# A change to a kernel

A Trainium2 kernel in raw Bass. Each change is traced through the code before it is run; then its result is given, and at the end why.

## The inputs

From the reference program:

~~~python
D_MODEL = 1024
BATCH = 1
SEQ = 128
DEPTH = 2
DEC_BATCH = 1
DEC_SEQ = 256
PAST_LEN = 128
GRID_W = 64
HEAD_DIM = 64
D_ATT = D_MODEL // 2
D_CMLP = D_MODEL // 4
D_CONV = D_MODEL - D_ATT - D_CMLP
D_MIX = D_ATT + D_CMLP + D_CONV
H_ATT = D_ATT // HEAD_DIM
H_CMLP = D_CMLP // HEAD_DIM
CHUNK = 128
CONV_W = 3
NA_KH = 8
NA_KW = 16
NA_QB = 16
NA_KB = 32
D_IN = 3 * D_ATT + 2 * D_CMLP + 3 * D_CONV
D_FF = 2816
N_EXPERTS = 8
TOP_K = 2
N_MOD = 6
EPS = 1e-6
NEG_INF = -1e30
N_DENSE = (DEPTH + 1) // 2
N_MOE = DEPTH // 2
kernel_name = "hybrid_natten_gmlp_shortconv_dit_step"
_drawn_inputs = setup_inputs
def setup_inputs(seed: int = 0) -> dict:
    key = jax.random.key(seed)
    ks = jax.random.split(key, 24)
    nrm = lambda k, shape, s: jax.random.normal(k, shape, jnp.float32) * s
    cache_shape = (DEC_BATCH, DEPTH, PAST_LEN, H_ATT, HEAD_DIM)
    return {
        'x_prompt': nrm(ks[0], (BATCH, SEQ, D_MODEL), 1.0),
        'x_sample': nrm(ks[1], (DEC_BATCH, DEC_SEQ, D_MODEL), 1.0),
        'cache_k': nrm(ks[2], cache_shape, 1.0),
        'cache_v': nrm(ks[3], cache_shape, 1.0),
        'c': nrm(ks[4], (DEC_BATCH, D_MODEL), 1.0),
        'c_ctx': nrm(ks[5], (D_MODEL,), 1.0),
        'w_ada': nrm(ks[6], (DEPTH, D_MODEL, N_MOD * D_MODEL), 0.5 * D_MODEL ** -0.5),
        'b_ada': nrm(ks[7], (DEPTH, N_MOD * D_MODEL), 0.01),
        'norm_g': 1.0 + nrm(ks[8], (DEPTH, 4, D_MODEL), 0.01),
        'w_in': nrm(ks[9], (DEPTH, D_MODEL, D_IN), D_MODEL ** -0.5),
        'w_out': nrm(ks[10], (DEPTH, D_MIX, D_MODEL), D_MIX ** -0.5),
        'rpb': nrm(ks[11], (DEPTH, H_ATT, 2 * NA_KH - 1, 2 * NA_KW - 1), 0.1),
        'g_v': 1.0 + nrm(ks[12], (DEPTH, D_CMLP), 0.01),
        'w_s': nrm(ks[13], (DEPTH, H_CMLP, CHUNK, CHUNK), CHUNK ** -0.5),
        'b_s': 1.0 + nrm(ks[14], (DEPTH, H_CMLP, CHUNK), 0.01),
        'w_conv': nrm(ks[15], (DEPTH, D_CONV, CONV_W), CONV_W ** -0.5),
        'w_ffn_gu': nrm(ks[16], (N_DENSE, D_MODEL, 2 * D_FF), D_MODEL ** -0.5),
        'w_ffn_d': nrm(ks[17], (N_DENSE, D_FF, D_MODEL), D_FF ** -0.5),
        'w_router': nrm(ks[18], (N_MOE, D_MODEL, N_EXPERTS), D_MODEL ** -0.5),
        'w_moe_gu': nrm(ks[19], (N_MOE, N_EXPERTS, D_MODEL, 2 * D_FF), D_MODEL ** -0.5),
        'w_moe_d': nrm(ks[20], (N_MOE, N_EXPERTS, D_FF, D_MODEL), D_FF ** -0.5),
    }
def setup_inputs(seed=0):
    import zlib
    import numpy as np
    out = dict(_drawn_inputs(seed))
    spreads = {}
    factors = {'rpb': 200.0,
     'g_v': 141.561,
     'b_s': 200.0,
     'cache_k': 8.0,
     'cache_v': 5.527,
     'norm_g': 2.875}
    for name, (base, spread) in spreads.items():
        noise = np.random.default_rng([zlib.crc32(name.encode()), seed]).standard_normal(out[name].shape)
        drawn = base * np.exp(spread * noise) if base else spread * noise
        out[name] = __import__('jax').numpy.asarray(drawn.astype(out[name].dtype))
    for name, factor in factors.items():
        out[name] = (out[name] * factor).astype(out[name].dtype)
    return out
~~~

## The kernel

This version passes the check below. Parts that the changes do not touch are left out, as marked.

~~~python
from contextlib import ExitStack
import concourse.bass as bass
from concourse import mybir
F32 = mybir.dt.float32
F32R = mybir.dt.float32r
I32 = mybir.dt.int32
U32 = mybir.dt.uint32
ALU = mybir.AluOpType
ACT = mybir.ActivationFunctionType
AX_X = mybir.AxisListType.X
P = 128
NT = 3
D = 1024
KT = D // P
DEPTH = 2
# ... lines 16 to 26 left out
FK = D_FF // P
NE = 8
N_MOD = 6
EPS = 1e-6
NEG = -1e30
GW = 64
KH, KW = 8, 16
# ... lines 34 to 42 left out
ADA_B = N_MOD * D // 512
WIN_B = 6
N_ADA, N_WIN, N_WOUT = 2 * ADA_B, 11, 4
GU_B = D_FF // 256
LAST_BLOCK = D_FF // 512
N_GU, N_WD = 2 * GU_B, FK // 2
N_FFN = N_GU + N_WD
HEAD = 4
MIXER = 10
# ... lines 52 to 56 left out
COLUMNS_AT = 448
# ... lines 58 to 77 left out
STREAM = stream()
PLACE = {c: n for n, c in enumerate(STREAM)}
N_ROWS = 2 * NT * P
# ... lines 81 to 84 left out
def turned(i):
    return sum(b // 2 not in (2, 5) for b in range(min(i + 1, ADA_B)))
def mix_col(kt):
# ... lines 88 to 94 stand in the diff
            return ctx.enter_context(nc.sbuf_tensor(name, shape, dt))
        def sem(name):
            return ctx.enter_context(nc.semaphore(name))
        ring = nc.sbuf_base + -nc.sbuf_base % 32
        raw = [sb(f"raw{i}", [P, CHUNK]) for i in range(RING)]
# ... lines 100 to 106 stand in the diff
        xsum = nc.alloc_sbuf_tensor_at("xsum", [P, KT, NT * P], F32, offset=rows)
        x = sb("x", [P, NT, D])
        f = sb("f", [P, NT, D])
        y_near = [None, xlo[:, :, :].bitcast(F32).rearrange("p a n -> p (a n)").rearrange("p (t n) -> p t n", t=NT)]
# ... lines 111 to 118 stand in the diff
        ss = sb("ss", [P, 10, NT])
        rs = sb("rs", [P, 10, NT])
        nm = sb("nm", [P, 4, 2, 2])
        den = sb("den", [P, 8, 2])
# ... lines 123 to 129 stand in the diff
        def at(name, off, shape, dt=F32):
            n = 4
            for s in shape[1:]:
                n *= s
            end[0] = max(end[0], arena + off + n)
            assert arena + off + n <= nc.sbuf_usable_end, (name, arena + off + n, nc.sbuf_usable_end)
            return nc.alloc_sbuf_tensor_at(name, shape, dt, offset=arena + off)
        hf = at("hf", 0, [P, KT, NT * P])
# ... lines 138 to 144 stand in the diff
        pT = at("pT", 62464, [P, 2, 2, NT * P])
# ... lines 146 to 148 left out
        cS = at("cS", 70656, [P, KT, 32])
        ws = at("ws", 68608, [P, 4, P])
        wsT = at("wsT", 68608, [P, 4, P])
        gvb = at("gvb", 81216, [P, D_CM])
# ... lines 153 to 159 stand in the diff
        hsum = at("hsum", 33792, [P, FK, NT * P])
        pg = at("pg", 67584, [P, NT, 256])
        gated = pg[:, :, :].rearrange("p t n -> p (t n)")
        hx = at("hx", 70656, [P, NT, D])
        y_near[0] = hx
        y_last = at("y_last", 0, [P, NT, D])
# ... lines 166 to 184 left out
        gates = at("gates", 83072, [P, 2, NT])
# ... lines 186 to 196 left out
        before = at("before", 76416, [P, P])
        pad = at("pad", 82240, [P, 2 * KW])
        ps = ctx.enter_context(nc.psum_tensor("ps", [P, 8, 512], F32))
# ... lines 200 to 206 left out
        s_pe = sem("s_pe")
# ... lines 208 to 212 left out
        s_brow = [sem(f"s_brow{i}") for i in range(2)]
        s_gb = sem("s_gb")
        s_modr = sem("s_modr")
        s_colmm = sem("s_colmm")
        s_modc = sem("s_modc")
        s_ss = sem("s_ss")
        s_sq = sem("s_sq")
        s_xn = sem("s_xn")
        s_tr = sem("s_tr")
# ... lines 222 to 228 left out
        s_ld = [[sem(f"s_ld{l}_{n}") for n in range(6)] for l in range(DEPTH)]
# ... lines 230 to 253 left out
        s_mt = sem("s_mt")
# ... lines 255 to 262 stand in the diff
        s_ht = sem("s_ht")
# ... lines 264 to 289 left out
        s_ye = sem("s_ye")
        s_yst = sem("s_yst")
        s_yfill = sem("s_yfill")
# ... lines 293 to 295 left out
        s_near_d = sem("s_near_d")
# ... lines 297 to 303 stand in the diff
        QK = [("q", 0), ("q", 1), ("q", 2), ("q", 3), ("c", 0), ("k", 0), ("k", 1), ("k", 2), ("k", 3)]
# ... lines 305 to 319 left out
        def chunk_src(n):
# ... lines 321 to 323 left out
            kind, l, j = STREAM[n]
# ... lines 325 to 331 left out
            if kind == "wout":
                return rows(w_out[l, 256 * j:256 * j + 256, :], 2)
            if kind == "exp":
                if j < LAST_BLOCK * 4:
                    part = j % 4
                    o = D_FF * (part // 2) + 512 * (j // 4)
# ... lines 338 to 345 stand in the diff
            free = [1, 3, 5, 6, 7] if s == 1 else [3, 4, 5, 6, 7]
# ... lines 347 to 383 left out
        def turn_steps(T, b):
            n = {1: 4, 2: 2, 3: 1}[T]
            out = []
            for i in range(0, ktiles(b), n):
                bank = 6 + b % 2 if T == 1 else 6 + i // n % 2
# ... lines 389 to 432 left out
        def _(sp):
            def load(n):
                if n >= RING:
                    sp.wait_ge(s_pe, n - RING + 1)
                src, k = chunk_src(n)
                for to, of in zip(raw_parts(n % RING, k), src):
                    sp.dma_start(to, of).then_inc(s_raw[n % RING], 16)
            sp.dma_start(sil[:, :, 0], c_ctx.rearrange("(k p) -> p k", p=P)).then_inc(s_c, 16)
            sp.dma_start(sil[:, :, 1], c[0].rearrange("(k p) -> p k", p=P)).then_inc(s_c, 16)
            for n in range(X_AFTER):
                load(n)
            sp.dma_start(x[:, 0, :], x_prompt[0]).then_inc(s_x, 16)
# ... lines 445 to 453 stand in the diff
            chain = Chain(pool, s_po)
            for l in range(DEPTH):
# ... lines 456 to 489 stand in the diff
                                         pattern=[[1, GW - KW]], channel_multiplier=-1))
                m = win_mask[o:o + GW, KW:GW]
                const(pool.affine_select(out=m, in_=m, compare_op=ALU.is_ge, fill=NEG, base=KW // 2 - 1 - KW,
                                         pattern=[[-1, GW - KW]], channel_multiplier=1))
# ... lines 494 to 504 left out
            pool.dma_start(rpb_rows.rearrange("l r q j -> (l r) (q j)"),
                           f[0:7 * NH * DEPTH, 0:2, :].rearrange("p t n -> p (t n)")).then_inc(s_rows, 16)
            def bias_rows(l):
                pool.wait_ge(s_rows, 16)
                for h in range(NH):
                    for r2 in range(2):
                        pool.dma_start(bias[GW * r2:GW * r2 + GW, h, :].rearrange("p (m k) -> p m k", m=NDR),
                                       bass.AP(rpb_rows.tensor, rpb_rows[l, 7 * h + 1 - r2, 0, KW - 1].offset,
                                               [[2 * KW - 1, GW], [2 * KW * GW, NDR], [1, GW]])
# ... lines 514 to 521 stand in the diff
                    brow(1, 0)
                    brow(1, 1)
                    norm_row(1, 1)
                    for i in range(2, MIXER):
                        brow(1, i)
                    pool.wait_ge(s_pe, PLACE["ffn", 0, N_FFN - 1] + 1)
                    bias_rows(l)
                    pool.wait_ge(s_xr, 6)
# ... lines 530 to 537 stand in the diff
                pool.dma_start(gvb[:, :], bass.AP(g_v.tensor, g_v[l].offset, [[0, P], [1, D_CM]])
                               ).then_inc(s_ld[l][2], 16)
# ... lines 540 to 547 stand in the diff
                else:
# ... lines 549 to 551 left out
                pool.dma_start(wcb[:, :, :].rearrange("p c j -> p (c j)"),
                               bass.AP(w_conv.tensor, w_conv[l].offset, [[0, P], [1, 3 * D_CV]])
                               ).then_inc(s_ld[l][3], 16)
                if l == 0:
                    for i in range(6, MIXER):
                        brow(l, i)
                shift_rows(l)
# ... lines 559 to 565 stand in the diff
                               pattern=[[1, P]], channel_multiplier=-1).then_inc(s_tri, 1)
            pool.iota(slots[:, :, :], [[0, NE], [P, NT]], base=0, channel_multiplier=1,
                      allow_small_or_imprecise_dtypes=True).then_inc(s_slot, 1)
            pool.iota(columns_of[:, :], [[1, NT * P]], base=0, channel_multiplier=0,
# ... lines 570 to 577 left out
            pool.wait_ge(s_yfill, 16 * N_ROWS // P)
# ... lines 579 to 581 left out
            def rows_of(e):
                for i in range(NT):
                    pool.indirect_dma_start(out=hx[:, i, :], out_offset=None, in_=h_rows[:, :],
                                            in_offset=bass.IndirectOffsetOnAxis(ap=lidx[:, e, i:i + 1], axis=0),
                                            bounds_check=N_ROWS - 1, oob_is_err=False).then_inc(s_hx, 16)
            def near_rows():
# ... lines 588 to 591 left out
                for k in range(2):
                    if k:
                        pool.wait_ge(s_pe, PLACE["exp", NE - 1, N_GU - 1] + 1)
# ... lines 595 to 600 left out
            for e in range(NE):
                if e == NE - 1:
                    near_rows()
                pool.wait_ge(s_ye, NT * (e + 1))
                for i in range(NT):
                    pool.indirect_dma_start(out=y_rows[:, :],
                                            out_offset=bass.IndirectOffsetOnAxis(ap=lidx[:, e, i:i + 1], axis=0),
                                            in_=f[:, i, :], in_offset=None,
                                            bounds_check=N_ROWS - 1, oob_is_err=False).then_inc(s_yst, 16)
# ... lines 610 to 614 left out
            for t in range(NT):
                pool.indirect_dma_start(out=y_last[:, t, :], out_offset=None, in_=y_rows[:, :],
                                        in_offset=bass.IndirectOffsetOnAxis(ap=last_idx[:, t:t + 1], axis=0),
                                        bounds_check=N_ROWS - 1, oob_is_err=False).then_inc(s_yl[t], 16)
        @block.scalar
        def _(act):
            chain = Chain(act, s_ac)
            state = {"n": 0}
            def split(n):
                m = NTH[n]
                act.wait_ge(s_raw[n % RING], 32 * (n // RING + 1))
                if m >= SPL:
                    act.wait_ge(s_pe, HALVED[m - SPL] + 1)
                act.activation(whi[m % SPL][:, :], raw[n % RING][:, :], ACT.Copy).then_inc(s_hi, 1)
# ... lines 629 to 638 left out
            def norm(s, l, half, n_next):
# ... lines 640 to 642 left out
                if s == 0:
                    act.wait_ge(s_x, 32)
                    act.wait_ge(s_const, N_CONST)
# ... lines 646 to 650 left out
                act.wait_ge(s_modc, 2 * l + half + 1)
                for kt in range(0, KT, 2 if s == 3 else 1):
                    act.wait_ge(s_tr, KT * s + kt + 1)
# ... lines 654 to 659 left out
            def residual(s, l, half):
                r = 5 * l + 2 + 2 * half
                flat = hf[:, :, :].rearrange("p a n -> p (a n)")
                for t in range(NT):
# ... lines 664 to 666 left out
                    else:
                        if t < NT - 1:
                            act.wait_ge(s_y, 2 * s + t + 1)
                        else:
                            last = ("wout", l, N_WOUT - 1) if half == 0 else ("ffn", 0, N_FFN - 1)
                            act.wait_ge(s_pe, PLACE[last] + 1)
                        src = ps[:, 2 * t:2 * t + 2, :].rearrange("p a n -> p (a n)")
                    rms(r, t, src, flat[:, D * t:D * t + D] if s < 3 else junk[:, :], D)
            def fetch_roots():
                act.activation(root[:, :], eps[:, :], ACT.Sqrt)
            def near_sum(t):
                act.wait_ge(s_near[0][t], 16)
# ... lines 679 to 689 stand in the diff
            act.wait_ge(s_c, 32)
            act.activation(sil[:, :, :], sil[:, :, :], ACT.Silu).then_inc(s_sil, 1)
            def gate_up(at, n1):
                def hi(b):
                    for i in range(2):
                        act.wait_ge(s_ht, 2 * b + i + 1)
                        act.activation(hhi[:, 2 * b + i, :], ps[:, 6 + i, 0:NT * P], ACT.Copy).then_inc(s_hhi, 1)
                for b in range(GU_B):
                    upto(at(2 * b + 3))
                    act.wait_ge(s_pe, at(2 * b + 1) + 1)
# ... lines 700 to 702 left out
                        ins = act.activation(pg[:, t, :], ps[:, 2 * t + b % 2, 0:256], ACT.Silu)
# ... lines 704 to 709 stand in the diff
                act.wait_ge(s_ga, 4 * i + 4)
                act.activation(xhi[:, 4 * i:4 * i + 4, 0:P], ps[:, 6 + i, :].rearrange("p (k n) -> p k n", k=4), ACT.Copy
                               ).then_inc(s_ghi, 4)
            def more(T, quarter, e):
# ... lines 714 to 716 left out
                for kt in range(KT):
                    act.wait_ge(s_more, KT * e + kt + 1)
                    act.activation(xhi[:, kt, P:P + w], ps[:, 6 + kt % 2, 0:w], ACT.Copy).then_inc(s_morea, 1)
            def gathered(e, i):
                act.wait_ge(s_ga, KT * e + 4 * i + 4)
                act.activation(xhi[:, 4 * i:4 * i + 4, 0:P], gathered_banks(i), ACT.Copy).then_inc(s_ghi, 4)
            def expert(T, quarter, e):
                n0, k = PLACE["exp", e, 0], e + 1
                def silu(b):
                    act.wait_ge(s_pe, n0 + gate_done(b) + 1)
# ... lines 727 to 738 left out
                def hi(b):
                    for bank, kts in turn_steps(T, b):
                        act.wait_ge(s_ht, FK * k + kts.stop)
                        act.activation(hhi[:, kts.start:kts.stop, 0:P * T],
                                       ps[:, bank, 0:P * T * len(kts)].rearrange("p (k n) -> p k n", k=len(kts)),
                                       ACT.Copy).then_inc(s_hhi, len(kts))
# ... lines 745 to 751 left out
                for q in range(FK // 2):
                    upto(n0 + N_GU + q + 2)
                    if q == 1:
                        hi(LAST_BLOCK)
                    if e < NE - 1 and q in GATHER_AT:
# ... lines 757 to 762 stand in the diff
                    act.wait_ge(s_yst, 16 * NT * e)
                if T + quarter < NT:
                    act.sem_inc(s_ye, NT - T - quarter)
                act.wait_ge(s_pe, n0 + N_FFN)
                for t in reversed(range(T)):
                    b = 2 * (NT - 1 - t)
                    act.activation(f[:, t, :], ps[:, b:b + 2, :].rearrange("p a n -> p (a n)"), ACT.Copy
                                   ).then_inc(s_ye, 1)
            def turned_qk(l, i):
                act.wait_ge(s_qk, len(QK) * l + i + 1)
                kind, j = QK[i]
# ... lines 774 to 779 left out
                act.activation(dst, src, ACT.Copy).then_inc(s_qka, 1)
            def exp(l, u):
# ... lines 782 to 790 left out
            def pt_copy(l, u):
# ... lines 792 to 798 left out
                act.activation(dst, src, ACT.Copy).then_inc(s_ptc, 1)
            def mixed(l, kt):
                act.wait_ge(s_mt, KT * l + kt + 1)
                act.activation(xhi[:, kt, :], ps[:, MIXED_BANK[kt], 0:384], ACT.Copy).then_inc(s_mhi, 1)
            def win(l):
                k = 0
                for p, w in enumerate(WIN_SEQ):
# ... lines 806 to 808 left out
                    for t in range(NT):
# ... lines 810 to 812 left out
                        if last:
                            if t < NT - 1:
                                act.wait_ge(s_win, 2 * WIN_B * l + 2 * k + t + 1)
                            else:
                                act.wait_ge(s_pe, n + 1)
# ... lines 818 to 835 left out
                    if p == 7:
                        act.wait_ge(s_pr, NT * WIN_B * l + 4 * NT)
                        act.dma_start(new_k[0, l].rearrange("p h d -> p (h d)"), pr[:, 0, OK:OK + D_ATT]
# ... lines 839 to 845 stand in the diff
                upto(PLACE["wout", l, 3])
                for kt in (6, 7):
                    mixed(l, kt)
            for l in range(DEPTH):
                norm(2 * l, l, 0, PLACE["win", l, WIN_SEQ[0]] + l)
                win(l)
# ... lines 852 to 858 stand in the diff
                norm(2 * l + 1, l, 1, n)
                if l == 0:
# ... lines 861 to 867 stand in the diff
            act.activation(ge[:, :, 1], ge[:, :, 0], ACT.Exp).then_inc(s_rte, 1)
            for i in range(6):
                act.wait_ge(s_bt, i + 1)
                t, h = divmod(i, 2)
                act.activation(f[:, t, 512 * h:512 * h + 512], ps[:, 6 + i % 2, :], ACT.Copy).then_inc(s_btc, 1)
            upto(PLACE["exp", 0, 0] + 1)
# ... lines 874 to 885 left out
        def _(dve):
# ... lines 887 to 903 left out
            def build_cs():
                chain(dve.memset(cS[:, :, :], 0.0))
                dve.tensor_copy(cS[:, :, 0:2], sil[:, :, :]).then_inc(s_cs, 1)
            def ada(l, i):
                n = PLACE["ada", l, 2 * i + 1]
                dve.wait_ge(s_pe, n + 1)
# ... lines 910 to 929 stand in the diff
                m = 2 * half
                src = [ps[:, 7, COLUMNS_AT + 16 * i:COLUMNS_AT + 16 * i + 16].rearrange("p (k g) -> p k g", g=2) for i in (m, m + 1)]
                dve.tensor_copy(modc[:, m, :, :], src[0])
                for g in range(2):
                    ins = dve.scalar_tensor_tensor(out=modc[:, m + 1, :, g], in0=src[1][:, :, g], scalar=1.0,
                                                   in1=gcol[:, l, half, :], op0=ALU.add, op1=ALU.mult)
                ins.then_inc(s_modc, 1)
            def scaled(s, l, half):
# ... lines 938 to 940 left out
                for t in range(NT):
                    inverse_rms(r, t)
                    dve.tensor_scalar(f[:, t, :], x[:, t, :], rs[:, r, t:t + 1], None, ALU.mult).then_inc(s_xn, 1)
            def norm(s, l, half):
                if s:
                    scaled(s, l, half)
                if s == 3:
                    dve.wait_ge(s_modc, 2 * l + half + 1)
                    for kt in range(1, KT, 2):
                        dve.wait_ge(s_tr, KT * s + kt + 1)
# ... lines 951 to 962 left out
            def residual(s, l, half, tiles=range(NT)):
                r = 5 * l + 2 + 2 * half
                for t in tiles:
# ... lines 966 to 976 stand in the diff
                                                   op0=ALU.mult, op1=ALU.mult))
                    dve.tensor_tensor(x[:, t, :], x[:, t, :], z1, ALU.add).then_inc(s_xr, 1)
            dve.memset(pad[:, :], 0.0).then_inc(s_padz, 1)
            dve.wait_ge(s_pad, 16 * DEPTH)
            rows = 7 * NH * DEPTH
# ... lines 982 to 1048 left out
            def expert(T, quarter, e):
                n0, k = PLACE["exp", e, 0], e + 1
                over = e if quarter else None
                def mult(b):
                    dve.wait_ge(s_sg, GU_B * k + units(b))
                    dve.wait_ge(s_pe, n0 + up_done(b) + 1)
                    for t in range(T):
                        bank, o = up_bank(T, t, b)
# ... lines 1057 to 1095 left out
                if quarter:
# ... lines 1097 to 1100 left out
                    dve.wait_ge(s_ye, NT * e + 1)
                    dve.wait_ge(s_pe, n0 + N_FFN)
# ... lines 1103 to 1105 left out
                    ins.then_inc(s_ye, 1)
            build_cs()
            for i in range(HEAD):
# ... lines 1109 to 1116 stand in the diff
                dst = qT[:, j, :] if kind == "q" else kc[:, j, 0:NT * P]
                dve.tensor_copy(dst, ps[:, 3 + i % 2, 0:NT * P]).then_inc(s_qkd, 1)
            def masked_bias(l):
                dve.wait_ge(s_ld[l][0], 16 * 2 * NH)
                dve.wait_ge(s_const, N_CONST)
                dve.tensor_tensor(bias[:, :, :].rearrange("p h (m k) -> p (h m) k", k=GW),
                                  bias[:, :, :].rearrange("p h (m k) -> p (h m) k", k=GW),
                                  win_mask[:, :].rearrange("p (a k) -> p a k", a=1).to_broadcast([P, NH * NDR, GW]),
                                  ALU.add).then_inc(s_bias, 1)
            def soft(l, u):
# ... lines 1127 to 1143 left out
                dve.tensor_scalar(nm[:, s, 1, :], nm[:, s, 0, :], -1.0, None, ALU.mult).then_inc(s_sm, 1)
            def out(l, u):
# ... lines 1146 to 1149 left out
                dve.tensor_tensor(pr[:, t, 64 * h:64 * h + 128].rearrange("p (a d) -> p a d", a=2),
                                  ps[:, 7, 0:128].rearrange("p (a d) -> p a d", a=2),
                                  rden[:, s, :].rearrange("p (a d) -> p a d", d=1).to_broadcast([P, 2, HD]),
                                  ALU.mult).then_inc(s_o, 1)
            def own_out(l):
                dve.wait_ge(s_pv, NU * l + N_OWN)
                chain(dve.reciprocal(rden[:, 0:N_OWN, :], den[:, 0:N_OWN, :]))
                dve.tensor_tensor(pr[:, 0, 0:D_ATT].rearrange("p (a d) -> p a d", d=HD),
# ... lines 1158 to 1160 left out
                                  ALU.mult).then_inc(s_o, N_OWN)
            def mixed(l, kt):
                dve.wait_ge(s_mhi, KT * l + kt + 1)
                dve.tensor_tensor(xlo[:, kt, :], ps[:, MIXED_BANK[kt], 0:384], xhi[:, kt, :].bitcast(F32),
                                  ALU.subtract).then_inc(s_mlo, 1)
# ... lines 1166 to 1299 left out
            dve.tensor_tensor(ntile[:, :], cnt[:, :], lg[:, 0, :], ALU.add).then_inc(s_nt, 1)
            dve.wait_ge(s_cols, 1)
            for t in range(NT):
                dve.tensor_scalar(pick[:, t, :], columns_of[:, :], rt[:, 0, 1, t:t + 1], rt[:, 0, 2, t:t + 1],
                                  ALU.is_equal, ALU.mult).then_inc(s_pick, 1)
# ... lines 1305 to 1322 left out
            for t in range(NT):
                dve.wait_ge(s_yl[t], 16)
                dve.wait_ge(s_near_d, t + 1)
                dve.scalar_tensor_tensor(out=y_last[:, t, :], in0=y_last[:, t, :], scalar=last_gate[:, t:t + 1],
                                         in1=hx[:, t, :], op0=ALU.mult, op1=ALU.add).then_inc(s_yc, 1)
# ... lines 1328 to 1331 left out
        def _(pe):
            def pe_done(ins):
                ins.then_inc(s_pe, 1)
# ... lines 1335 to 1341 left out
            def warm(n, bank):
                for _ in range(n):
                    pe.matmul(ps[:, bank, NT * P:NT * P + P], ident[:, :], ident[:, :], start=True, stop=True)
            def ada_turn(l, i):
                mod, h = divmod(i, 2)
                if mod in (2, 5):
# ... lines 1348 to 1359 stand in the diff
                    pe.wait_ge(s_cs, 1 if i == 0 else 2)
                if (l, i) == (0, HEAD):
                    pe.wait_ge(s_hf, KT)
                if (l, i) in ADA_IN_FFN:
                    pe.wait_ge(s_modr, ADA_B * l + i)
                elif i >= 2:
                    pe.wait_ge(s_modr, ADA_B * l + i - 1)
                for h in range(2):
                    n = PLACE["ada", l, 2 * i + h]
# ... lines 1369 to 1376 stand in the diff
                if i not in (0, MIXER) and (l, i) != (0, HEAD):
# ... lines 1378 to 1386 left out
            def turn_x(s, kt):
                for t in range(NT):
                    if kt == 0:
                        pe.wait_ge(s_xn, NT * s + t + 1)
                    ins = pe.transpose(ps[:, turn_banks(s)[kt], P * t:P * t + P], f[:, t, P * kt:P * kt + P],
                                       ident[:, :])
                ins.then_inc(s_tr, 1)
            def head():
                for i in range(HEAD):
                    if i == 1:
                        pe.wait_ge(s_const, N_CONST)
# ... lines 1398 to 1404 left out
                ada_turn(0, HEAD - 1)
                turn_x(0, 5)
                pe.wait_ge(s_modr, HEAD)
                turn_x(0, 6)
# ... lines 1409 to 1419 stand in the diff
                        else:
# ... lines 1421 to 1439 left out
            def turn_qk(l, i):
                kind, j = QK[i]
# ... lines 1442 to 1457 left out
            def score(l, u):
                t, h = UNITS[u]
                j = h // 2
                if u == 0:
                    pe.wait_ge(s_qka, 5 * (l + 1))
                    pe.wait_ge(s_qkd, 4 * (l + 1))
                    pe.wait_ge(s_modr, ADA_B * (l + 1) if l else MIXER)
# ... lines 1465 to 1576 left out
            def down(T, hi_of, lo_of, place, nk, wait, s_done, between=None, even_banks=None, bank=lambda t: 2 * t,
# ... lines 1578 to 1600 left out
            def wout(l):
                def wait(q):
                    pe.wait_ge(s_lo, NTH[PLACE["wout", l, q]] + 1)
                    pe.wait_ge(s_mlo, KT * l + 2 * q + 2)
# ... lines 1605 to 1611 left out
                def between(q):
                    if q == 0:
                        for kt in (2, 3, 4, 5):
                            mixed(l, kt)
# ... lines 1616 to 1640 stand in the diff
                    if b:
# ... lines 1642 to 1679 left out
            def dense():
# ... lines 1681 to 1685 left out
                def banks_free(b):
                    l, i = ADA_IN_GU[b]
                    pe.wait_ge(s_modr, ADA_B * l + i + 1)
                    if (l, i) == (1, HEAD):
                        pe.wait_ge(s_modc, 3)
                def between(q):
                    if q in ADA_IN_WD:
                        if q == min(ADA_IN_WD):
                            pe.wait_ge(s_hlo, 2 * GU_B)
# ... lines 1695 to 1703 stand in the diff
                project(between)
# ... lines 1705 to 1744 left out
            def expert(T, quarter, e):
# ... lines 1746 to 1877 left out
                down(T, hhi, hlo, lambda q: PLACE["exp", e, N_GU + q], FK, wait, None, between,
                     bank=lambda t: 2 * (NT - 1 - t))
# ... lines 1880 to 1915 left out
            for kt in range(KT):
# ... lines 1917 to 1923 stand in the diff
def kernel(**inputs):
# ... lines 1925 to 1928 left out
    arrays, args = {}, []
    for name in _INS:
        a = _np.ascontiguousarray(inputs[name])
        arrays[f"in_{name}_dram"] = a
        args.append(nc.dram_tensor(f"in_{name}_dram", a.shape, mybir.dt.from_np(a.dtype), kind="ExternalInput").ap())
    for i, shape in enumerate(_OUTS):
        args.append(nc.dram_tensor(f"out_{i}_dram", shape, F32, kind="ExternalOutput").ap())
# ... lines 1936 to 1941 stand in the diff
~~~

## The check

Each version is built for the chip and then run in the instruction-level simulator with its race detector on. The run must end, and the outputs must be finite and agree with the reference within bounds. A version can fail by a data race, a semaphore race, a deadlock, NaN or inf, wrong values, a read of memory that it has not written, or a refusal by the build. The simulator fills memory that was never written with NaN and refuses most reads of bytes that still belong to an earlier tile.

## Change 1, to the kernel above

~~~diff
--- before.py
+++ after.py
@@ -88,7 +88,7 @@
     return [OQ, OQ + 128, OQ + 256, OQ + 384, OU, OU + 128, OB, OB + 128][kt]
 def build(nc, x_prompt, x_sample, cache_k, cache_v, c, c_ctx, w_ada, b_ada, norm_g, w_in, w_out, rpb,
           g_v, w_s, b_s, w_conv, w_ffn_gu, w_ffn_d, w_router, w_moe_gu, w_moe_d,
-          y_prompt, y_sample, new_k, new_v, h_rows, y_rows, rpb_rows):
+          y_prompt, y_sample, new_k, new_v, h_rows, y_rows, rpb_rows, gate_rows):
     with ExitStack() as ctx:
         ctx.enter_context(nc.allow_non_contiguous_dma(reason="a few small vectors go to columns"))
         def sb(name, shape, dt=F32):
@@ -100,7 +100,10 @@
         assert nc.sbuf_base == ring + 4 * CHUNK * RING
         wlo = [nc.alloc_sbuf_tensor_at(f"wlo{i}", [P, CHUNK], F32R, offset=ring + 4 * CHUNK * i) for i in range(RING)]
         whi = [sb(f"whi{i}", [P, CHUNK], F32R) for i in range(SPL)]
+        turned_x = nc.sbuf_base + -nc.sbuf_base % 32
         xhi = sb("xhi", [P, KT, NT * P], F32R)
+        assert nc.sbuf_base == turned_x + 4 * KT * NT * P
+        gate_last = nc.alloc_sbuf_tensor_at("gate_last", [P, 2, D], F32, offset=turned_x)
         rows = nc.sbuf_base + -nc.sbuf_base % 32
         xlo = sb("xlo", [P, KT, NT * P], F32R)
         assert nc.sbuf_base == rows + 4 * KT * NT * P
@@ -111,8 +114,7 @@
         pS = f[:, :, :].rearrange("p t n -> p (t n)").rearrange("p (s h k) -> p s h k", s=4, h=2)
         ident = sb("ident", [P, P])
         iota = sb("iota", [P, NE])
-        sel = sb("sel", [P, 2])
-        selb = sb("selb", [P, 2, P])
+        sel = sb("sel", [P, 4, 2])
         sil = sb("sil", [P, KT, 2])
         gcol = sb("gcol", [P, DEPTH, 2, KT])
         modc = sb("modc", [P, 4, KT, 2])
@@ -123,7 +125,10 @@
         rden = sb("rden", [P, 8, 2])
         eps = sb("eps", [P, 1])
         root = sb("root", [P, 1])
-        gate_f = sb("gate_f", [P, D])
+        brow_of = sb("brow_of", [P, 2, P])
+        mrow = sb("mrow", [P, 2, P])
+        grow = sb("grow", [P, 2, P])
+        gate_f = sb("gate_f", [P, 2, P])
         arena = nc.sbuf_base
         arena += -arena % 64
         end = [arena]
@@ -138,7 +143,6 @@
         pr = at("pr", 0, [P, NT, D_IN])
         qT = at("qT", 33792, [P, 4, NT * P])
         kc = at("kc", 39936, [P, 4, NT * P + P])
-        stage = at("stage", 33792, [P, NT, D])
         bias = at("bias", 48128, [P, NH, NDR * GW])
         cv = at("cv", 60416, [P, D_ATT])
         ck = at("ck", 62464, [P, D_ATT])
@@ -153,7 +157,7 @@
         sq = at("sq", 82240, [P, D_CM])
         wcb = at("wcb", 71680, [P, D_CV, 3])
         bs = at("bs", 74752, [P, 4])
-        gate_m = at("gate_m", 74784, [P, D])
+        gate_m = at("gate_m", 74784, [P, 2, P])
         win_mask = at("win_mask", 80960, [P, GW])
         hhi = at("hhi", 0, [P, FK, NT * P], F32R)
         hlo = at("hlo", 33792, [P, FK, NT * P], F32R)
@@ -255,8 +259,8 @@
         s_mhi = sem("s_mhi")
         s_mlo = sem("s_mlo")
         s_y = sem("s_y")
-        s_gtc = sem("s_gtc")
-        s_gt = sem("s_gt")
+        s_grow = sem("s_grow")
+        s_gin = sem("s_gin")
         s_xr = sem("s_xr")
         s_sg = sem("s_sg")
         s_pm = sem("s_pm")
@@ -297,7 +301,7 @@
         s_yl = [sem(f"s_yl{t}") for t in range(NT)]
         s_yc = sem("s_yc")
         s_rest = sem("s_rest")
-        N_CONST = 7
+        N_CONST = 6
         UNITS = [(0, h) for h in range(0, NH, 2)] + [(t, h) for h in range(0, NH, 2) for t in (1, 2)]
         NU = len(UNITS)
         N_OWN = NH // 2
@@ -338,8 +342,6 @@
                     return rows(w_moe_gu[0, l, 512 * (part % 2):512 * (part % 2) + 512, o:o + 512], 4)
                 return ffn_src(w_moe_gu[0, l], w_moe_d[0, l], j)
             return ffn_src(w_ffn_gu[0], w_ffn_d[0], j)
-        def ada_stage(l, i):
-            return stage if l == 0 and i < HEAD else f
         def turn_banks(s):
             if s == 0:
                 return list(range(KT))
@@ -445,9 +447,9 @@
             sp.dma_start(x[:, 1:3, :], x_sample[0].rearrange("(t p) d -> p t d", p=P)).then_inc(s_x, 16)
             for n in range(X_AFTER, len(STREAM)):
                 if n == PLACE["ffn", 0, N_GU + 5]:
-                    sp.wait_ge(s_modr, ADA_B)
+                    sp.wait_ge(s_xn, 2 * NT)
                     for i in range(N_ROWS // P):
-                        sp.dma_start(y_rows[P * i:P * i + P, :], gate_f[:, :]).then_inc(s_yfill, 16)
+                        sp.dma_start(y_rows[P * i:P * i + P, :], f[:, 2, :]).then_inc(s_yfill, 16)
                 load(n)
         @block.gpsimd
         def _(pool):
@@ -456,34 +458,31 @@
                 for i in range(2):
                     pool.dma_start(gcol[:, l, i, :], norm_g[l, 2 * i].rearrange("(k p) -> p k", p=P)
                                    ).then_inc(s_gcol, 16)
-            def clear_brow(l, i):
-                chain(pool.memset(ada_stage(l, i)[:, 2, :], 0.0))
             def brow(l, i):
                 if ADA_B * l + i >= 2:
                     pool.wait_ge(s_modr, ADA_B * l + i - 1)
-                o = b_ada[l, 512 * i:512 * i + 512].offset
-                pool.dma_start(ada_stage(l, i)[0:2, 2, 512 * (i % 2):512 * (i % 2) + 512],
-                               bass.AP(b_ada.tensor, o, [[0, 2], [1, 512]])).then_inc(s_brow[i % 2], 16)
+                pool.dma_start(brow_of[:, i % 2, :],
+                               bass.AP(b_ada.tensor, b_ada[l, 512 * i:512 * i + 512].offset, [[P, 4], [0, 32], [1, P]])
+                               ).then_inc(s_brow[i % 2], 16)
             def norm_row(l, j):
-                pool.dma_start(f[:, 1, :], bass.AP(norm_g.tensor, norm_g[l, j, :].offset, [[0, P], [1, D]])
-                               ).then_inc(s_gb, 16)
-            clear_brow(0, 0)
+                if l or j == 3:
+                    pool.wait_ge(s_modr, ADA_B * l + 6 * (j // 2))
+                for h in range(2):
+                    pool.dma_start(grow[:, h, :], bass.AP(norm_g.tensor, norm_g[l, j, 512 * h:512 * h + 512].offset,
+                                                          [[P, 4], [0, 32], [1, P]])).then_inc(s_gb, 16)
             brow(0, 0)
             brow(0, 1)
             const = Chain(pool, s_const)
             chain(pool.memset(ident[:, :], 0.0))
-            chain(pool.memset(sel[:, :], 0.0))
+            chain(pool.memset(sel[:, :, :], 0.0))
             chain(pool.memset(win_mask[:, :], 0.0))
             const(pool.memset(eps[:, :], EPS))
             const(pool.iota(iota[:, :], [[1, NE]], base=0, channel_multiplier=0,
                             allow_small_or_imprecise_dtypes=True))
             const(pool.affine_select(out=ident[:, :], in_=ident[:, :], compare_op=ALU.not_equal, fill=1.0,
                                      base=0, pattern=[[-1, P]], channel_multiplier=1))
-            for o in (0, 32, 64, 96):
-                chain(pool.affine_select(out=sel[:, :], in_=sel[:, :], compare_op=ALU.not_equal, fill=1.0,
-                                         base=-o, pattern=[[-1, 2]], channel_multiplier=1))
-            for g in range(2):
-                const(pool.tensor_copy(selb[:, g, :], sel[:, g:g + 1].to_broadcast([P, P])))
+            const(pool.affine_select(out=sel[:, :, :], in_=sel[:, :, :], compare_op=ALU.not_equal, fill=1.0,
+                                     base=0, pattern=[[-32, 4], [-1, 2]], channel_multiplier=1))
             for o in (0, GW):
                 m = win_mask[o:o + GW, 0:GW - KW]
                 chain(pool.affine_select(out=m, in_=m, compare_op=ALU.is_ge, fill=NEG, base=KW // 2,
@@ -514,8 +513,6 @@
                                        ).then_inc(s_ld[l][0], 16)
             for l in range(DEPTH):
                 if l:
-                    pool.wait_ge(s_tr, 2 * KT)
-                    clear_brow(0, MIXER)
                     norm_row(0, 3)
                     brow(0, 10)
                     brow(0, 11)
@@ -530,8 +527,6 @@
                 else:
                     brow(l, 2)
                     brow(l, 3)
-                    pool.wait_ge(s_tr, KT)
-                    clear_brow(l, HEAD)
                     norm_row(l, 1)
                     brow(l, 4)
                     brow(l, 5)
@@ -540,8 +535,6 @@
                 pool.dma_start(ws[:, :, :], w_s[l].rearrange("h p q -> p h q")).then_inc(s_ld[l][1], 16)
                 pool.dma_start(bs[:, :], b_s[l].rearrange("h p -> p h")).then_inc(s_ld[l][2], 16)
                 if l:
-                    pool.wait_ge(s_tr, KT * (2 * l + 1))
-                    clear_brow(l, MIXER)
                     norm_row(l, 3)
                     brow(l, 10)
                     brow(l, 11)
@@ -559,7 +552,6 @@
             pool.wait_ge(s_mlo, 2 * KT)
             pool.dma_start(wr[:, :, :], w_router[0].rearrange("(k p) e -> p k e", p=P)).then_inc(s_wr, 16)
             pool.wait_ge(s_mlo, 2 * KT)
-            pool.wait_ge(s_gt, 12)
             chain(pool.memset(ones[:, :], 1.0))
             chain(pool.memset(before[:, :], 1.0))
             pool.affine_select(out=before[:, :], in_=before[:, :], compare_op=ALU.is_gt, fill=0.0, base=0,
@@ -679,11 +671,18 @@
                 act.wait_ge(s_near_idx, 1)
                 act.activation(hx[:, t, :], hx[:, t, :], ACT.Copy, scale=near_gates[:, 0, t:t + 1]
                                ).then_inc(s_near_a, 1)
-            def gates(s):
-                for i in range(4):
-                    act.wait_ge(s_gt, 4 * s + i + 1)
-                    act.activation(f[:, i // 2, 512 * (i % 2):512 * (i % 2) + 512], ps[:, 6 + i % 2, :], ACT.Copy
-                                   ).then_inc(s_gtc, 1)
+            def gate_out(s, tile):
+                act.wait_ge(s_modr, 6 * (s + 1))
+                for g in range(2):
+                    act.dma_start(gate_rows[s, g].rearrange("(h j n) -> j h n", h=2, j=4), tile[g:P:32, :, :]
+                                  ).then_inc(s_grow, 16)
+            def gate_in(s, to):
+                act.wait_ge(s_grow, 32 * (s + 1))
+                act.dma_start(to.rearrange("p g n -> p (g n)"),
+                              bass.AP(gate_rows.tensor, gate_rows[s].offset, [[0, P], [1, 2 * D]])).then_inc(s_gin, 16)
+            def last_gate_in():
+                act.wait_ge(s_pe, PLACE["exp", NE - 1, N_GU - 1] + 1)
+                gate_in(3, gate_last[:, :, :])
             act.wait_ge(s_padz, 1)
             for l in range(DEPTH):
                 act.dma_start(pad[7 * NH * l:7 * NH * (l + 1), 0:2 * KW - 1], rpb[l, :, 4:11, :]).then_inc(s_pad, 16)
@@ -704,6 +703,10 @@
                     ins.then_inc(s_sg, 1)
                     if b:
                         hi(b - 1)
+                    if b == 4:
+                        gate_out(1, gate_f)
+                    if b == 6:
+                        gate_in(1, f[:, 0:2, :])
                 upto(n1)
                 hi(GU_B - 1)
             def picked(i):
@@ -757,6 +760,8 @@
                         gathered(e + 1, GATHER_AT[q])
                     if e == NE - 1 and 7 <= q < 7 + NT:
                         near_sum(q - 7)
+                if e == NE - 1:
+                    last_gate_in()
                 if e == 0:
                     act.wait_ge(s_scat, 16 * 2 * NT)
                 else:
@@ -839,7 +844,11 @@
                                       ).then_inc(s_kv, 16)
                         act.dma_start(new_v[0, l].rearrange("p h d -> p (h d)"), pr[:, 0, OV:OV + D_ATT]
                                       ).then_inc(s_kv, 16)
+                        gate_out(2 * l, gate_m)
+                        if l:
+                            gate_out(3, gate_f)
                     k += last
+                gate_in(2 * l, f[:, 0:2, :])
                 upto(PLACE["wout", l, 2])
                 for kt in (2, 3, 4, 5):
                     mixed(l, kt)
@@ -852,7 +861,6 @@
                 n = PLACE["wout", l, N_WOUT - 1] + 2
                 upto(n - 1)
                 fetch_roots()
-                gates(2 * l)
                 upto(n)
                 act.wait_ge(s_kv, 32 * (l + 1))
                 residual(2 * l, l, 0)
@@ -861,7 +869,6 @@
                     gate_up(lambda j: PLACE["ffn", 0, j], PLACE["ffn", 0, N_GU + 2])
                     upto(PLACE["ffn", 0, N_FFN - 1])
                     fetch_roots()
-                    gates(1)
                     upto(PLACE["win", 1, WIN_SEQ[0]] + 1)
                     residual(1, 0, 1)
             act.wait_ge(s_rt, 1)
@@ -910,20 +917,20 @@
                 bank = ada_bank(l, i)
                 dve.wait_ge(s_brow[i % 2], 16 * (ADA_B // 2 * l + i // 2 + 1))
                 mod, h = divmod(i, 2)
-                st = ada_stage(l, i)
-                row = st[:, 2, 512 * (i % 2):512 * (i % 2) + 512]
+                row = brow_of[:, i % 2, :]
                 if mod in (2, 5):
-                    dve.wait_ge(s_gb, 32 * l + (16 if mod == 2 else 32))
-                    if (l, i) == (1, MIXER):
-                        dve.wait_ge(s_yfill, 16 * N_ROWS // P)
-                    gate = (gate_m if mod == 2 else gate_f)[:, 512 * h:512 * h + 512]
-                    chain(dve.tensor_tensor(gate, ps[:, bank, :], row, ALU.add))
-                    dve.tensor_tensor(gate, gate, st[:, 1, 512 * h:512 * h + 512], ALU.mult).then_inc(s_modr, 1)
+                    dve.wait_ge(s_gb, 64 * l + (32 if mod == 2 else 64))
+                    if l and mod == 2 and h == 0:
+                        dve.wait_ge(s_grow, 32)
+                    if l and mod == 5 and h == 0:
+                        dve.wait_ge(s_gin, 32)
+                    gate = (gate_m if mod == 2 else gate_f)[:, h, :]
+                    chain(dve.tensor_tensor(gate, ps[:, bank, 0:P], row, ALU.add))
+                    dve.tensor_tensor(gate, gate, grow[:, h, :], ALU.mult).then_inc(s_modr, 1)
                 else:
                     if i >= 2:
                         dve.wait_ge(s_colmm, turned(ADA_B) * l + turned(i - 2))
-                    dve.tensor_tensor(st[:, 0, 512 * (i % 2):512 * (i % 2) + 512], ps[:, bank, :], row, ALU.add
-                                      ).then_inc(s_modr, 1)
+                    dve.tensor_tensor(mrow[:, i % 2, :], ps[:, bank, 0:P], row, ALU.add).then_inc(s_modr, 1)
             def mod_columns(l, half):
                 dve.wait_ge(s_colmm, turned(ADA_B) * l + HEAD * (half + 1))
                 dve.wait_ge(s_gcol, 16 * 2 * DEPTH)
@@ -966,11 +973,13 @@
                     g = min(t, 1)
                     inverse_rms(r, t)
                     if s == 3:
-                        dve.wait_ge(s_gt, 12 + g + 1)
+                        dve.wait_ge(s_gin, 16 * 4)
                         y, z1 = y_last[:, t, :], y_last[:, t, :]
-                        gate = ps[:, 2 * g:2 * g + 2, :].rearrange("p a n -> p (a n)")
+                        gate = gate_last[:, g, :]
                     else:
-                        dve.wait_ge(s_gtc, 4 * s + 4)
+                        dve.wait_ge(s_gin, 16 * (s + 1))
+                        if s == 1:
+                            dve.wait_ge(s_yfill, 16 * N_ROWS // P)
                         y, z1 = ps[:, 2 * t:2 * t + 2, :].rearrange("p a n -> p (a n)"), f[:, 2, :]
                         gate = f[:, g, :]
                     chain(dve.scalar_tensor_tensor(out=z1, in0=y, scalar=rs[:, r, t:t + 1], in1=gate,
@@ -1109,8 +1118,8 @@
                 ada(0, i)
                 if i == 2:
                     scaled(0, 0, 0)
+            mod_columns(0, 0)
             upto(PLACE["win", 0, WIN_SEQ[0]])
-            mod_columns(0, 0)
             def turned_qk(l, i):
                 dve.wait_ge(s_qk, len(QK) * l + i + 1)
                 kind, j = QK[i]
@@ -1348,12 +1357,9 @@
                     return
                 m = [0, 1, None, 2, 3][mod]
                 pe.wait_ge(s_modr, ADA_B * l + i + 1)
-                for j in range(4):
-                    o = COLUMNS_AT + 16 * m + 2 * (4 * h + j)
-                    a = 512 * (i % 2) + P * j
-                    ins = pe.matmul(ps[:, 7, o:o + 2], ada_stage(l, i)[:, 0, a:a + P], sel[:, :],
-                                    start=True, stop=True)
-                ins.then_inc(s_colmm, 1)
+                o = COLUMNS_AT + 16 * m + 8 * h
+                pe.matmul(ps[:, 7, o:o + 8], mrow[:, i % 2, :], sel[:, :, :].rearrange("p j g -> p (j g)"),
+                          start=True, stop=True).then_inc(s_colmm, 1)
             def ada(l, i):
                 bank = ada_bank(l, i)
                 if (l, i) in ((0, 0), ADA_IN_FFN[0]):
@@ -1369,8 +1375,9 @@
                     pe.wait_ge(s_raw[n % RING], 32 * (n // RING + 1))
                     w = raw[n % RING][:, :].rearrange("p (k n) -> p k n", k=4)
                     for k in range(4):
-                        ins = pe.matmul(ps[32 * k:32 * k + 32, bank, :], cS[:, 4 * h + k, :], w[:, k, :],
-                                        start=(h == 0), stop=(h == 1))
+                        for j in range(4):
+                            ins = pe.matmul(ps[32 * j:32 * j + 32, bank, 0:P], cS[:, 4 * h + k, :],
+                                            w[:, k, P * j:P * j + P], start=(h == 0 and k == 0), stop=(h == 1 and k == 3))
                     pe_done(ins)
                 if l == 0 and i < HEAD:
                     return
@@ -1409,11 +1416,10 @@
                 pe.wait_ge(s_modc, 1)
                 turn_x(0, 7)
             def norm(s):
-                pe.wait_ge(s_gtc, 4 * s)
                 warm(22, 6)
                 for kt in range(KT):
                     if kt == 1 and s == 2:
-                        pe.wait_ge(s_modc, s + 1)
+                        pe.wait_ge(s_modc, 4)
                     if kt >= 5:
                         if s == 3:
                             rows_out(pe, kt - 5)
@@ -1616,25 +1622,8 @@
                     if q == 1:
                         for kt in (6, 7):
                             mixed(l, kt)
-                    if q == 2:
-                        pe.wait_ge(s_mlo, KT * (l + 1))
-                        gates(2 * l, gate_m)
                 steps = [(2, 1), (0, 0), (0, 1), (1, 0), (1, 1), (2, 0)]
                 down(NT, xhi, xlo, lambda q: PLACE["wout", l, q], KT, wait, s_y, between, first=steps, before=before)
-            def gates(s, gate):
-                for i in range(4):
-                    if i >= 2:
-                        pe.wait_ge(s_gtc, 4 * s + i - 1)
-                    ins = pe.matmul(ps[:, 6 + i % 2, :], selb[:, i // 2, :],
-                                    gate[:, 512 * (i % 2):512 * (i % 2) + 512], start=True, stop=True)
-                    ins.then_inc(s_gt, 1)
-            def last_gates():
-                pe.wait_ge(s_ye, NT * NE)
-                for g in range(2):
-                    for h in range(2):
-                        ins = pe.matmul(ps[:, 2 * g + h, :], selb[:, g, :], gate_f[:, 512 * h:512 * h + 512],
-                                        start=True, stop=True)
-                    ins.then_inc(s_gt, 1)
             def turn(b):
                 pe.wait_ge(s_pm, b + 1)
                 for i in range(2):
@@ -1695,9 +1684,6 @@
                         ada(*ADA_IN_WD[q])
                     if q == max(ADA_IN_WD) + 2:
                         ada_turn(1, MIXER - 1)
-                    if q == 8:
-                        pe.wait_ge(s_modc, 4)
-                        gates(1, gate_f)
                 def ready(kt):
                     pe.wait_ge(s_xlo, KT + kt + 1)
                 gate_up(lambda j: PLACE["ffn", 0, j], ready, middle, banks_free)
@@ -1917,7 +1903,6 @@
                 picked(kt)
             pe.wait_ge(s_nt, 1)
             by_tiles(pe, "pe", expert)
-            last_gates()
 _INS = ['x_prompt', 'x_sample', 'cache_k', 'cache_v', 'c', 'c_ctx', 'w_ada', 'b_ada', 'norm_g', 'w_in', 'w_out',
         'rpb', 'g_v', 'w_s', 'b_s', 'w_conv', 'w_ffn_gu', 'w_ffn_d', 'w_router', 'w_moe_gu', 'w_moe_d']
 _OUTS = [(1, P, D), (1, 2 * P, D), (1, DEPTH, P, NH, HD), (1, DEPTH, P, NH, HD)]
@@ -1936,6 +1921,7 @@
     args.append(nc.dram_tensor("h_rows", (N_ROWS, D), F32, kind="Internal").ap())
     args.append(nc.dram_tensor("y_rows", (N_ROWS, D), F32, kind="Internal").ap())
     args.append(nc.dram_tensor("rpb_rows", (DEPTH, 7 * NH, GW, 2 * KW), F32, kind="Internal").ap())
+    args.append(nc.dram_tensor("gate_rows", (2 * DEPTH, 2, D), F32, kind="Internal").ap())
     build(nc, *args)
     r = _run(nc, [arrays], core_ids=[0])
     return tuple(r.results[0][f"out_{i}_dram"] for i in range(len(_OUTS)))
~~~

### Trace

1. Inventory, in diff order.
 - `build` gains DRAM `gate_rows` (4, 2, 1024).
 - `gate_last` aliases `xhi`.
 - `sel` becomes [P,4,2], and `selb` and `stage` go.
 - `brow_of`, `mrow` and `grow` are new, each [P,2,P]; `gate_f` and `gate_m` shrink to [P,2,P].
 - `s_gtc` and `s_gt` go; `s_grow` and `s_gin` come. N_CONST goes from 7 to 6.
 - `y_rows` is filled from `f[:, 2, :]` after `s_xn` 6.
 - Pool: `clear_brow` and its `s_tr` waits go; `brow` and `norm_row` use a [[P,4],[0,32],[1,P]] source; one affine_select builds `sel`; the `s_gt` 12 wait goes.
 - Act: `gate_out`, `gate_in` and `last_gate_in` replace `gates`.
 - DVE: `ada` works on 128 columns, `residual` waits on `s_gin`, and `mod_columns(0, 0)` moves earlier.
 - PE: one 8-column matmul per turn, `ada` as 4 by 4 matmuls, the `modc` waits move, and the gate matmuls go.

2. Does the ada sum stay right? For unit i, the 512 columns are cut into j = 0..3 of 128. `ps[32 * j:32 * j + 32, bank, 0:P]` takes `cS[:, 4 * h + k, :]` against `w[:, k, P * j:P * j + P]`, summed over h 0..1 and k 0..3. That is all eight K tiles. `start` is true only at h=0, k=0, once per j, and each j is its own quadrant. As the PSUM page of the Trainium skill states, a first matmul clears bits only on the bank and quadrants it writes. The four groups therefore do not clear each other. All 128 partitions are written.

3. Columns: partition 32j+g holds group g, columns 128j... `sel` is 1 where p - 32j - g = 0. The matmul of `mrow` with eight `sel` columns gives out[n, 2j+g] at 448+16m+8h+2j+g. `mod_columns` reads 16 columns as "(k g)" with k = 4h+j, so they match. Partitions 32j+2 and up of `mrow` hold zero from the zero columns of `cS` plus the bias. They are finite and are multiplied by zero in `sel`.

4. N_CONST: the `const` calls shown in the hunk go from eps, iota, ident and two selb copies to eps, iota, ident and sel, so 5 becomes 4. The total goes from 7 to 6. This closes.

5. Is `mrow` overwritten too early? Unit i >= 2 waits for `turned(i - 2)`, which counts the turn that read slot i%2. Slots of `brow_of` are guarded by `s_modr >= ADA_B*l + i - 1`, so unit i-2 is done. `grow`: `norm_row(0,3)` waits `s_modr` 6, after units 4 and 5 used it; `norm_row(1,1)` waits 12; `norm_row(1,3)` waits 18. The `s_gb` thresholds are 32, 64, 96 and 128, and each pair is issued only after the earlier pair was consumed. No ambiguity arises there.

6. Operand shapes. `brow_of[:, i % 2, :]` is [128,128] and its source is [4,32,128]: equal element counts, differing ranks. The Trainium skill does not say how the builder judges this, so it is no finding. `tile[g:P:32, :, :]` is [4,2,128] against "(h j n) -> j h n", also [4,2,128]; the partition step is in dim 0. `gate_in` covers [128, 2048] on both sides.

7. `mod_columns(0, 0)` before `upto`: DVE waits `s_colmm` 4. PE reaches that in `head` through `ada_turn(0, HEAD - 1)`, and PE then waits `s_modc` 1 before `turn_x(0, 7)`. No cycle shows in the printed lines.

8. Fill of `y_rows` from `f[:, 2, :]`: `s_xn` 6 means that `scaled` for s=1 wrote all of f. The next write there is `z1` in residual 1, and `if s == 1: dve.wait_ge(s_yfill, ...)` covers it. `gate_in(1, f[:, 0:2, :])` touches tiles 0 and 1 only, after `norm` of s=1 waited for the transposes.

9. `gate_last` over `xhi`: `last_gate_in` waits for the last gate/up chunk of expert 7, the last matmuls to read `xhi`. 2*1024*4 = 8192 bytes fit in 12288. Residual 3 waits `s_gin` 64. `gate_in(3)` is the fourth 16.

10. `gate_m` reuse: layer 1, mod 2 waits `s_grow` 32. Were only the two DMAs of `gate_out(0)` in flight then? Act runs `gate_in(0)`, with its own wait for 32, before it can issue `gate_out(1)` at b == 4. So 32 means both finished. `gate_f` for (1, 10) waits `s_gin` 32, which follows `s_grow` 64. Both close.

11. Now the counts of `s_grow` in full.
 - Layer 0: `gate_out(0)` gives +16, +16; `gate_in(0)` waits 32.
 - Dense: `gate_out(1)` brings 64; `gate_in(1)` waits 64.
 - Layer 1, p == 7: `gate_out(2 * l, gate_m)` issues two DMAs, then `if l: gate_out(3, gate_f)` issues two more. After the loop, `gate_in(2, ...)` runs `act.wait_ge(s_grow, 32 * (s + 1))`, that is 96.
 
 At that wait four DMAs may be in flight, carrying the count from 64 to 128. Can the two of `gate_out(3)` supply the 32? The only wait between the pairs is `s_modr >= 24`.

12. Does `s_modr` 24 imply that the pair of `gate_out(2)` completed? The DVE increments to 24 come from (1,10) and (1,11), which wait on `s_gb`, `s_brow`, PE and `s_gin` 32. None waits on `s_grow` 96. Is the shared Act queue enough? The DMA page of the Trainium skill says that completion is not FIFO per issuing engine, and that two DMAs in flight on one semaphore can fill each other's count. So 96 may be met by the increments of both DMAs of gate 3, or by a mixture, and a mixture may reach it while a write of `gate_rows[2]` is unfinished. `gate_in(2)` would then read DRAM rows without order behind their write.

13. Does any other wait close it? `s_kv` counts other DMAs, and `residual(2)` waits `s_gin` 48, which follows the bad wait. Nothing printed closes it. `gate_in(3)` waits 128, the full count, so it is sound.

14. Remaining: `gate_in(2 * l, f[:, 0:2, :])` overwrites `pS`, a view of f. Whether the last exponentials and transposes precede it sits in left-out lines 806 to 835. PE's wait for `s_modc` 4 at kt 1 of norm 2 stands in for the removed one, and the last layer-1 turn, units up to 9, is in `dense`. `gate_out(3)` waiting for 24 at p == 7 depends on the left-out order of ada units.

15. Weighing: arithmetic, layout and reuse hold. The wait for 96 in layer 1 can be met by different increments on every schedule in which gate 3's writes are issued before gate 2's finish. The unordered DRAM read follows from that wait, so the semaphore race is met first. The forecast is a semaphore race on `s_grow`.

Verdict before the run: it fails with a semaphore race (chance of passing: 14 in 100).

### Result

The version failed with a semaphore race.

~~~text
SemaphoreRace: Activation (I-2365) waits for semaphore $175 s_grow >= 96, which can be met by Activation (I-2281) (incremented it to 80), Activation (I-2282) (incremented it to 96) and also by Activation (I-2284) (incremented it to 112), Activation (I-2285) (incremented it to 128): on hardware the wait may pass after either.
~~~

## Trying a fix

Steps 11 and 12 found it: 80 and 96 are the pair of `gate_out(2)`, 112 and 128 that of `gate_out(3)`, and `gate_in(2)` waits for 96. A repair must land the first pair before the second issues; a wait there leaves `gate_in` in place.

~~~diff
--- before.py
+++ after.py
@@ -847,4 +847,5 @@
                         gate_out(2 * l, gate_m)
                         if l:
+                            act.wait_ge(s_grow, 32 * (2 * l + 1))
                             gate_out(3, gate_f)
                     k += last
~~~

With l = 1 the new wait is for 96, and before it only six DMAs of `s_grow` have been issued, so each must have finished. The increments to 112 and 128 then follow the counted ones, also for the later wait in `gate_in(2)`. `gate_in(3)` still counts all 128. No new cycle arises, since issued DMAs wait for no engine. The remaining risk is a second fault in left-out lines, such as the reuse of `f` or the order of the `s_modc` waits. Chance of passing: 80 in 100.

The patched version passed the check.

The patch cures the fault: `gate_out(3, gate_f)` is now issued only once the pair of `gate_out(2)` has landed, and the run bears out both that and the forecast that no new cycle arises. The patched version was not run on a chip. It gives up the overlap of the two pairs, since Act stops at the new wait. Calling `gate_out(3, gate_f)` after `gate_in(2 * l, f[:, 0:2, :])` is another place to mend, untested. The sentence before the patch that a repair must land the first pair before the second issues is too strict: a semaphore for each pair, or a wait of `gate_in(2)` for the full 128, would also end the ambiguity.

## Why change 1 failed

The rule comes from the message and agrees with the DMA page of the Trainium skill: a wait must not be satisfiable by different increments, and DMAs of one issuing engine need not complete in order. Before the change the gates were spread over the partitions by matmuls with `selb`, ordered by `s_gt` and `s_gtc`, so no DMA count stood between writer and reader.

The fault is one on a chip too: `gate_in(2)` could read rows of `gate_rows[2]` that have not landed, and would take whatever that memory held before as gates for layer 1's first residual. That consequence was not run.

The trace in hindsight. The forecast was right, by the true cause. Step 11 decided it by counting `s_grow` through both layers, and step 12 ruled out the Act queue and `s_modr` 24 as an order. The patched version keeps the [4,2,128] stores, the rank difference of step 6, the `gate_last` placement and the `pS` overlap of step 14, so the check accepts them; that settles nothing about the chip. Step 14 rested on left-out lines and said so.

To carry over. When a change puts several groups of increments on one cumulative semaphore, list at each wait the increments that it does not count. Where the increments are equal, as here, each of them must be ordered after that wait, or after the increments that the wait counts. Where neither order can be shown, order them, wait for the full count, or give each group its own semaphore.
